# A change to a kernel

A Trainium2 kernel in raw Bass. Each change is traced through the code before it is run; then its result is given, and at the end why.

## The inputs

From the reference program:

~~~python
D_MODEL = 1024
BATCH = 1
SEQ = 512
DEPTH = 2
CHUNK = 64
HEAD_DIM = 64
A_HEADS = 8
A_LEFT_CHUNKS = 8
A_BAND = (A_LEFT_CHUNKS + 1) * CHUNK
REL_CLIP = 128
A_WIDTH = A_HEADS * HEAD_DIM
B_HEADS = 8
B_KV_HEADS = 2
B_WINDOW = 128
B_LEFT_CHUNKS = B_WINDOW // CHUNK - 1
B_BAND = (B_LEFT_CHUNKS + 1) * CHUNK
B_WIDTH = B_HEADS * HEAD_DIM
B_KV_WIDTH = B_KV_HEADS * HEAD_DIM
N_BRANCHES = 2
IN_COLS = 3 * A_WIDTH + B_WIDTH + 2 * B_KV_WIDTH + N_BRANCHES * D_MODEL
D_FF = 2816
N_EXPERTS = 8
TOP_K = 2
D_FF_EXPERT = 1408
N_DENSE = (DEPTH + 1) // 2
N_MOE = DEPTH // 2
EPS = 1e-6
NEG_INF = -1e30
kernel_name = "hybrid_chunk_relpos_swa_sink_moe"
_drawn_inputs = setup_inputs
def setup_inputs(seed: int = 0) -> dict:
    key = jax.random.key(seed)
    ks = jax.random.split(key, 20)
    def nrm(k, shape, scale):
        return jax.random.normal(k, shape, jnp.float32) * scale
    return {
        "x": nrm(ks[0], (BATCH, SEQ, D_MODEL), 1.0),
        "norm_mix": 1.0 + nrm(ks[1], (DEPTH, D_MODEL), 0.05),
        "w_in": nrm(ks[2], (DEPTH, D_MODEL, IN_COLS), D_MODEL ** -0.5),
        "b_gate": nrm(ks[3], (DEPTH, N_BRANCHES * D_MODEL), 0.1),
        "rel_bias": nrm(ks[4], (DEPTH, A_HEADS, 2 * REL_CLIP + 1), 0.1),
        "sinks": nrm(ks[5], (DEPTH, B_HEADS), 0.5),
        "w_branch_a": nrm(ks[6], (DEPTH, A_WIDTH, D_MODEL), A_WIDTH ** -0.5),
        "w_branch_b": nrm(ks[7], (DEPTH, B_WIDTH, D_MODEL), B_WIDTH ** -0.5),
        "w_out": nrm(ks[8], (DEPTH, D_MODEL, D_MODEL), D_MODEL ** -0.5),
        "norm_ffn": 1.0 + nrm(ks[9], (DEPTH, D_MODEL), 0.05),
        "ffn_w_gate": nrm(ks[10], (N_DENSE, D_MODEL, D_FF), D_MODEL ** -0.5),
        "ffn_w_up": nrm(ks[11], (N_DENSE, D_MODEL, D_FF), D_MODEL ** -0.5),
        "ffn_w_down": nrm(ks[12], (N_DENSE, D_FF, D_MODEL), D_FF ** -0.5),
        "w_router": nrm(ks[13], (N_MOE, D_MODEL, N_EXPERTS), D_MODEL ** -0.5),
        "moe_w_gate": nrm(ks[14], (N_MOE, N_EXPERTS, D_MODEL, D_FF_EXPERT), D_MODEL ** -0.5),
        "moe_w_up": nrm(ks[15], (N_MOE, N_EXPERTS, D_MODEL, D_FF_EXPERT), D_MODEL ** -0.5),
        "moe_w_down": nrm(ks[16], (N_MOE, N_EXPERTS, D_FF_EXPERT, D_MODEL), D_FF_EXPERT ** -0.5),
        "norm_final": 1.0 + nrm(ks[17], (D_MODEL,), 0.05),
    }
def setup_inputs(seed=0):
    import zlib
    import numpy as np
    out = dict(_drawn_inputs(seed))
    spreads = {}
    factors = {'b_gate': 3.989, 'rel_bias': 2.921, 'sinks': 3.804}
    for name, (base, spread) in spreads.items():
        noise = np.random.default_rng([zlib.crc32(name.encode()), seed]).standard_normal(out[name].shape)
        drawn = base * np.exp(spread * noise) if base else spread * noise
        out[name] = __import__('jax').numpy.asarray(drawn.astype(out[name].dtype))
    for name, factor in factors.items():
        out[name] = (out[name] * factor).astype(out[name].dtype)
    return out
~~~

## The kernel

This version passes the check below. Parts that the changes do not touch are left out, as marked.

~~~python
from contextlib import ExitStack
import concourse.bass as bass
from concourse import mybir
F32 = mybir.dt.float32
F32R = mybir.dt.float32r
BF16 = mybir.dt.bfloat16
U32 = mybir.dt.uint32
I32 = mybir.dt.int32
ALU = mybir.AluOpType
ACT = mybir.ActivationFunctionType
AX = mybir.AxisListType
P = 128
D = 1024
T = 512
DEPTH = 2
KD = D // P
TT = T // P
HEADS = 8
HD = 64
D_FF = 2816
KF = D_FF // P
EPS = 1e-6
SCALE = HD ** -0.5
REL = 3 * P
REL_AT = (7, 9)
MASKED = -1e30
UNIT = 8 * P
RAW = 4
SPL = 2
N_PROJ, N_V, N_GATE, N_BR, N_OUT = 13, 5, 16, 8, 8
U_V = N_PROJ
U_GATE = U_V + N_V
U_BR = U_GATE + N_GATE
U_OUT = U_BR + N_BR
N_MIX = U_OUT + N_OUT
N_GU = 2 * KF
DOWN_TILES = (8, 8, 6)
N_DOWN = 3 * KD
N_FFN = N_GU + N_DOWN
MIX_START = (0, N_MIX + N_FFN)
FFN_START = N_MIX
STEPS = 2 * HEADS * TT
PLAIN = 3
FFN_END = FFN_START + N_GU
HALF_T = T // 2
PT_BLOCKS = 10
U_ROUTER = MIX_START[1] + N_MIX
EXPERTS = 8
D_FFE = 1408
KFE = D_FFE // P
CHUNKS = (4, 4, 3)
N_DOWN_E = KFE + 1
M_RAW, M_SPL = 12, 6
# ... lines 54 to 60 stand in the diff
LISTS = ROUNDS * EXPERTS * SLOTS
PAD_H, PAD_Y = T, 2 * T
LOOP_SLOT = 16
def build_kernel(nc, xT, g_mix, w_in, b_gate, rel_ext, sinks, w_a, w_b, w_out, g_ffn, w_gu, w_down, w_router,
                 moe_gu, moe_down, g_ffn_row, g_final_row, out):
    ctx = ExitStack()
    with ctx:
        def sb(name, shape, dt=F32, where=ctx):
            return where.enter_context(nc.sbuf_tensor(name, shape, dt))
        def sem(name):
            return ctx.enter_context(nc.semaphore(name))
        norm = sb("norm", [P, T])
        ident = sb("ident", [P, P])
        ones = sb("ones", [P, P])
        mean_of = sb("mean_of", [P, 1])
        warm = sb("warm", [P, 1])
        idle = sb("idle", [P, P], BF16)
        eps = sb("eps", [P, 1])
        root_ = sb("root_", [P, TT])
        rinv = sb("rinv", [P, 2 * DEPTH, TT])
        gains = sb("gains", [P, 2 * DEPTH, KD])
        rms_inv = sb("rms_inv", [P, T])
        dense = ExitStack()
        xs = sb("xs", [P, KD, T], F32, dense)
        h_hi = sb("h_hi", [P, KD, T], F32R, dense)
        h_lo = sb("h_lo", [P, KD, T], F32R, dense)
        raw = sb("raw", [P, RAW, UNIT], F32, dense)
        w_hi = sb("w_hi", [P, SPL, UNIT], F32R, dense)
        w_lo = sb("w_lo", [P, SPL, UNIT], F32R, dense)
        attn = ExitStack()
        gated_place = ExitStack()
        gates = sb("gates", [P, N_GATE, T], F32, gated_place)
        gated_place.close()
        merged_place = ExitStack()
        merged = sb("merged", [P, N_GATE, T], F32R, merged_place)
        merged_place.close()
        k_hi = sb("k_hi", [P, HEADS, T], F32R, attn)
        k_lo = sb("k_lo", [P, HEADS, T], F32R, attn)
        kb_hi = sb("kb_hi", [P, 2, T], F32R, attn)
        kb_lo = sb("kb_lo", [P, 2, T], F32R, attn)
        q_both = sb("q_both", [P, 2 * HEADS, T], F32R, attn)
        v_both = sb("v_both", [P, TT, 2 * N_V, P], F32R, attn)
        probs = sb("probs", [P, 2, T], F32, attn)
        pT_hi = sb("pT_hi", [P, PT_BLOCKS, P], F32R, attn)
        pT_lo = sb("pT_lo", [P, PT_BLOCKS, P], F32R, attn)
        bias = norm[:, 0:2 * P]
        bias_t = sb("bias_t", [P, 2, T + 1], F32, attn)
        y_other = sb("y_other", [P, T], F32, attn)
        y_sum = sb("y_sum", [P, T], F32, attn)
        alibi = sb("alibi", [P, 2 * P], F32, attn)
        far = sb("far", [P, DEPTH, HEADS], F32, attn)
        sink = sb("sink", [P, DEPTH, HEADS], F32, attn)
        nfar = sb("nfar", [P, DEPTH, HEADS], F32, attn)
        bg = sb("bg", [P, DEPTH, N_GATE], F32, attn)
        stat = sb("stat", [P, 6, 4], F32, attn)
        t_top = sb("t_top", [P, 3, 2, HALF_T], F32R, attn)
        attn.close()
        gated_full = ExitStack()
        full = sb("full", [P, KF, 2, T], F32, gated_full)
        gated_full.close()
        ffn = ExitStack()
        a_both = sb("a_both", [P, KF, 2, T], F32R, ffn)
        a_hi, a_lo = a_both[:, :, 0, :], a_both[:, :, 1, :]
        t_low = sb("t_low", [P, 9, 2, HALF_T], F32R, ffn)
        ffn.close()
        sums = (norm, y_other, y_sum)
        def t_split(t, k2):
            if t == 3:
                return [a_both[:, KF - 2 + part, k2, :].rearrange("p (b c) -> p b c", c=HALF_T) for part in range(2)]
            at = [4 * t + 2 * part + k2 for part in range(2)]
            return [t_low[:, i, :, :] if i < 9 else t_top[:, i - 9, :, :] for i in at]
        def h_full(k):
            return full[:, 6 + k, 0, :]
        def h_block(half, tokens):
            return full[:, 6 + 4 * half:10 + 4 * half, 0, tokens].rearrange("p (a b) c -> p a b c", b=2)
        def t_full(t):
            return full[:, 6 + 2 * t:8 + 2 * t, 1, :].rearrange("p a (b c) -> p a b c", c=HALF_T)
        def t_pair(t, k2):
            return full[:, 6 + 2 * t + k2, 1, :].rearrange("p (b c) -> p b c", c=HALF_T)
        routed = ExitStack()
        x_rows = sb("x_rows", [P, TT, D], F32, routed)
        h_rows = sb("h_rows", [P, TT, D], F32, routed)
        m_raw = sb("m_raw", [P, M_EARLY, UNIT], F32, routed)
        m_hi = sb("m_hi", [P, M_SPL - 1, UNIT], F32R, routed)
        m_lo = sb("m_lo", [P, M_SPL - 1, UNIT], F32R, routed)
        gf_row = sb("gf_row", [P, D], F32, routed)
        rt = sb("rt", [P, 14, TT, EXPERTS], F32, routed)
        r1 = sb("r1", [P, 12, TT], F32, routed)
        picks = sb("picks", [P, TT, EXPERTS], BF16, routed)
        before = sb("before", [P, P], BF16, routed)
        all_ones = sb("all_ones", [P, P], BF16, routed)
        spot = sb("spot", [P, 12, 2 * TT], F32, routed)
        entry = sb("entry", [P, 2 * TT, 2], F32, routed)
        zeros = sb("zeros", [1, D], F32, routed)
        numbers = sb("numbers", [P, P], F32, routed)
        in_column = sb("in_column", [P, 2 * TT, LISTS], F32, routed)
        row_hit = sb("row_hit", [P, 2 * TT, P], F32R, routed)
        entry_hit = sb("entry_hit", [P, 2 * TT, LISTS, 2], F32R, routed)
        lists = sb("lists", [P, LISTS, 2], U32, routed)
        last_row = sb("last_row", [P, SLOTS, TT], F32, routed)
        last_gate = sb("last_gate", [P, TT], F32, routed)
        tile_base = sb("tile_base", [P, TT], F32, routed)
        counts = sb("counts", [P, EXPERTS], I32, routed)
        most = sb("most", [P, 1], I32, routed)
        routed.close()
        dense.close()
        expert = ExitStack()
        m_raw_last = sb("m_raw_last", [P, UNIT], F32, expert)
        m_hi_last = sb("m_hi_last", [P, UNIT], F32R, expert)
        m_lo_last = sb("m_lo_last", [P, UNIT], F32R, expert)
        y_last_lo = sb("y_last_lo", [P, D], F32R, expert)
        xg = sb("xg", [P, SLOTS, D], F32, expert)
        xt = sb("xt", [P, KD, 4 * P], F32R, expert)
# ... lines 174 to 179 stand in the diff
        y_stage = sb("y_stage", [P, SLOTS, D], F32, expert)
        at_both = sb("at_both", [P, KFE, P], F32R, expert)
        expert.close()
        logits_T = y_stage[0:2 * EXPERTS, 0, 0:T]
        by_token = lambda tile: tile[:].rearrange("p f c -> p (f c)")[:, 0:T]
        y_other_half = m_other[:].rearrange("p i f c -> p (i f c)")[0:TAIL, 0:D]
        flat = lambda tile: tile[:].rearrange("p f c -> p (f c)")[:, 0:D]
        last_parts = ((flat(at_hi), flat(at_lo)), (flat(at_both), y_last_lo[:]))
        last_hit = row_hit[:].rearrange("p (s t) c -> p s t c", s=SLOTS)
        def raw_of(u):
            b = u % M_RAW
            return m_raw[:, b, :] if b < M_EARLY else h_rows[:, b - M_EARLY, :] if b < M_EARLY + TT else m_raw_last[:]
        def hi_of(u):
            return m_hi[:, u % M_SPL, :] if u % M_SPL < M_SPL - 1 else m_hi_last[:]
        def lo_part(u):
            return m_lo[:, u % M_SPL, :] if u % M_SPL < M_SPL - 1 else m_lo_last[:]
        def y_of(t, c):
            return raw_of(2 * M_RAW + 2 * t + c)
        h_dram = nc.dram_tensor("h_dram", [T + 1, D], F32, kind="Internal").ap()
        rel_rows = nc.dram_tensor("rel_rows", [DEPTH, HEADS, P, REL], F32, kind="Internal").ap()
        y_dram = nc.dram_tensor("y_dram", [2 * T, D], F32, kind="Internal").ap()
        y_more = nc.dram_tensor("y_more", [2 * T, D], F32, kind="Internal").ap()
        ps = ctx.enter_context(nc.psum_tensor("ps", [P, 8, T], F32))
        S_BANK, T_BANK, O_BANK, SUM_BANK = 2, 4, 6, 7
        SQ_BANK, IDLE_BANK = 2, 6
        UNIT_BANKS, LOGIT_BANK = (0, 1, 4, 5), 6
        raw_full = [sem(f"raw_full{i}") for i in range(RAW)]
        hi_ready, lo_ready = sem("hi_ready"), sem("lo_ready")
        unit_done = sem("unit_done")
        gains_in, small_in = sem("gains_in"), sem("small_in")
        x_in = [sem(f"x_in{k}") for k in range(KD)]
        basics, consts = sem("basics"), sem("consts")
        const_step = sem("const_step")
        drained_act, drained_dve = sem("drained_act"), sem("drained_dve")
        x_updated, squared, summed = sem("x_updated"), sem("squared"), sem("summed")
        mean_ready, norm_root, rinv_ready = (sem(n) for n in ("mean_ready", "norm_root", "rinv_ready"))
        rms_ready, h_hi_ready, h_lo_ready = sem("rms_ready"), sem("h_hi_ready"), sem("h_lo_ready")
        kq_scaled, kq_hi_ready = sem("kq_scaled"), sem("kq_hi_ready")
        gate_scaled, ffn_scaled = sem("gate_scaled"), sem("ffn_scaled")
        vT_scaled, vT_turned, v_hi_ready, v_lo_ready = sem("vT_scaled"), sem("vT_turned"), sem("v_hi_ready"), sem("v_lo_ready")
        bias_in, bias_masked, bias_ready = sem("bias_in"), sem("bias_masked"), sem("bias_ready")
        k_doubled = sem("k_doubled")
        scores_ready, nmax_ready = sem("scores_ready"), sem("nmax_ready")
        exp_ready, rcp_ready, probs_ready, sink_column = sem("exp_ready"), sem("rcp_ready"), sem("probs_ready"), sem("sink_column")
        pT_ready, pT_hi_ready, pT_lo_ready, pv_done = sem("pT_ready"), sem("pT_hi_ready"), sem("pT_lo_ready"), sem("pv_done")
        y_moved, y_added, y_hi_ready, y_lo_ready = sem("y_moved"), sem("y_added"), sem("y_hi_ready"), sem("y_lo_ready")
        gated, merged32, merged_hi, merged_lo = sem("gated"), sem("merged32"), sem("merged_hi"), sem("merged_lo")
        silu_ready, act_ready, a_hi_ready, a_lo_ready = sem("silu_ready"), sem("act_ready"), sem("a_hi_ready"), sem("a_lo_ready")
        seven_hi, seven_lo, seven_done, sums_ready = sem("seven_hi"), sem("seven_lo"), sem("seven_done"), sem("sums_ready")
        t_full_ready, t_hi_ready, t_lo_ready = sem("t_full_ready"), sem("t_hi_ready"), sem("t_lo_ready")
        p1_kept, seven_sums, seven_lo_pool = sem("p1_kept"), sem("seven_sums"), sem("seven_lo_pool")
        out_sent = sem("out_sent")
        m_full = [sem(f"m_full{i}") for i in range(M_RAW)]
        m_hi_ready, m_lo_ready, m_done = sem("m_hi_ready"), sem("m_lo_ready"), sem("m_done")
        rows_turned, rows_copied = sem("rows_turned"), sem("rows_copied")
        h32_ready = sem("h32_ready")
        logits_ready, logits_turned = sem("logits_ready"), sem("logits_turned")
        gap_ready, gap_exp = sem("gap_ready"), sem("gap_exp")
        route_consts, route_step, picks_ready, ranks_ready = sem("route_consts"), sem("route_step"), sem("picks_ready"), sem("ranks_ready")
        places_ready, lists_summed, lists_ready, counts_ready = sem("places_ready"), sem("lists_summed"), sem("lists_ready"), sem("counts_ready")
        pool_step = sem("pool_step")
        rows_in = sem("rows_in")
        zero_row_sent, h_row_sent = sem("zero_row_sent"), sem("h_row_sent")
        xg_in = [sem("xg_in0"), sem("xg_in1")]
        xt_turned, xt_hi_ready, xt_lo_ready = sem("xt_turned"), sem("xt_hi_ready"), sem("xt_lo_ready")
        m_silu_ready, m_act_ready = sem("m_silu_ready"), sem("m_act_ready")
        at_turned, at_hi_ready, at_lo_ready = sem("at_turned"), sem("at_hi_ready"), sem("at_lo_ready")
        y_copied = sem("y_copied")
        tail_clear, tail_moved, tail_summed, tail_up = sem("tail_clear"), sem("tail_moved"), sem("tail_summed"), sem("tail_up")
        y_sent = [sem("y_sent0"), sem("y_sent1")]
        stage_free = sem("stage_free")
        moe_done = sem("moe_done")
        rel_copied = [sem("rel_copied0"), sem("rel_copied1")]
        zero_sent, mix_open, premixed = sem("zero_sent"), sem("mix_open"), sem("premixed")
        y0_done = sem("y0_done")
        last_rows_ready, last_hi, last_lo, placed, kept = (sem(n) for n in ("last_rows_ready", "last_hi", "last_lo", "placed", "kept"))
        y_back = [sem(f"y_back{m}") for m in range(2 * TT)]
        mixed, mix_step, sq_ready, root_ready, inv_ready, scaled, act_out, dve_out = sem("mixed"), sem("mix_step"), sem("sq_ready"), sem("root_ready"), sem("inv_ready"), sem("scaled"), sem("act_out"), sem("dve_out")
        N_SMALL = 5
        def expert_units():
            for c, nb in enumerate(CHUNKS):
# ... lines 261 to 269 left out
        CHUNK_END = {c: {w: max(u for u, x in enumerate(UNITS) if x[0] == w and x[1] == c) for w in ("gate", "up")}
                     for c in range(len(CHUNKS))}
# ... lines 272 to 310 left out
        T_MOVES = 2 * len(CHUNKS) + 1
        def slot_columns(sl):
            return slice(TAIL, CAP) if sl == 0 else slice(0, TAIL)
        def x_part(part, sl):
            if sl == 0:
                return slice(P + part * P, 2 * P + part * P)
            return slice(3 * P, 3 * P + TAIL) if part else slice(P - TAIL, P)
        def at_parts(sl, c0, c1):
            if sl == 0:
                return at_hi[:, c0:c1, :], at_lo[:, c0:c1, :]
            return at_both[:, c0:c1, 0:TAIL], at_both[:, c0:c1, HALF:HALF + TAIL]
        def used_columns(of, sl):
            return of if sl == 0 else of[:, :, 0:TAIL]
# ... lines 324 to 550 left out
        def _(pool):
# ... lines 552 to 717 left out
            def where_used(p, sl, second_round, move):
                rows = (P, TAIL)[sl]
# ... lines 720 to 727 left out
            def gather(p, second_round=False):
                for sl in range(SLOTS):
# ... lines 730 to 733 left out
                    if p == 0:
                        rows_in_slot((P, TAIL)[sl])
# ... lines 736 to 785 left out
        def _(act_):
# ... lines 787 to 1050 left out
            def section(i, first, slots, last=False):
                def low_columns(which, bank, nb):
                    A.activation(m_other[:, which, 0:nb, 0:TAIL], ps[:, bank:bank + nb, CAP + P:2 * CAP], ACT.Copy)
                    A.activation(m_other[:, which, 0:nb, TAIL:CAP], ps[:, bank:bank + nb, CAP:CAP + P], ACT.Copy).then_inc(tail_moved, 1)
# ... lines 1055 to 1059 left out
                for u in range(M_UNITS):
# ... lines 1061 to 1064 left out
                    for c in range(len(CHUNKS)):
                        if u == CHUNK_END[c]["up"] and slots > 1:
                            if c:
                                A.wait_ge(tail_up, i * len(CHUNKS) + (len(CHUNKS) * first + c))
                            low_columns(1, UP_BANKS[c], CHUNKS[c])
# ... lines 1070 to 1072 left out
                    for c in range(len(CHUNKS)):
                        nb, w = CHUNKS[c], CHUNKS[c] * P
                        if u == CHUNK_END[c]["gate"]:
                            if slots > 1:
                                if c == 0:
                                    A.wait_ge(y_copied, i * SLOTS + (SLOTS * first + SLOTS))
                                else:
                                    A.wait_ge(tail_summed, i * len(CHUNKS) + (len(CHUNKS) * first + c))
                                low_columns(0, GATE_BANKS[c], nb)
                                A.wait_ge(tail_summed, i * len(CHUNKS) + (len(CHUNKS) * first + c + 1))
# ... lines 1083 to 1086 left out
                    if u in TURNED_AT:
                        c = TURNED_AT[u]
                        nb = CHUNKS[c]
# ... lines 1090 to 1106 left out
                if slots > 1:
                    A.activation(y_other_half,
                                 ps[HALF:HALF + TAIL, Y_BANKS[1]:Y_BANKS[1] + 2, :].rearrange("p b c -> p (b c)"),
# ... lines 1110 to 1151 left out
        def _(V):
# ... lines 1153 to 1515 left out
            link(V.scalar_tensor_tensor(out=row, in0=rounds, scalar=-float(TAIL), in1=row, op0=ALU.mult, op1=ALU.add))
# ... lines 1517 to 1552 left out
            tail_row = sums[0:TAIL, SLOTS * LAST + 1, 0:1].to_broadcast([TAIL, TT])
            link(V.memset(last_row[:, 1, :], -1.0))
            V.tensor_tensor(last_row[0:TAIL, 1, :], tile_base[0:TAIL, :], tail_row, ALU.add)
            V.tensor_tensor(last_row[HALF:HALF + TAIL, 1, :], tile_base[0:TAIL, :], tail_row, ALU.add)
# ... lines 1557 to 1576 left out
            def section(i, first, slots, last=False):
                moves0 = T_MOVES * first
                for u in range(M_UNITS):
                    for c in range(len(CHUNKS)):
                        nb, w = CHUNKS[c], CHUNKS[c] * P
# ... lines 1582 to 1585 left out
                        if u == CHUNK_END[c]["up"] and slots > 1:
# ... lines 1587 to 1591 left out
                            V.wait_ge(tail_up, i * len(CHUNKS) + (len(CHUNKS) * first + c + 1))
# ... lines 1593 to 1605 left out
                    if u in TURNED_AT:
                        c = TURNED_AT[u]
                        nb = CHUNKS[c]
# ... lines 1609 to 1615 left out
                if last:
# ... lines 1617 to 1621 left out
                    if slots == 1:
                        V.sem_inc(tail_summed, len(CHUNKS))
                        V.sem_inc(tail_up, len(CHUNKS))
                    return
                if slots > 1:
                    V.wait_ge(stage_free, i * SLOTS + (SLOTS * first + 2))
                    V.wait_ge(tail_moved, i * T_MOVES + (moves0 + T_MOVES))
                    V.tensor_tensor(y_stage[0:TAIL, 1, :], ps[0:TAIL, Y_BANKS[1]:Y_BANKS[1] + 2, :].rearrange("p b c -> p (b c)"),
                                    y_other_half, ALU.add).then_inc(y_copied, 1)
                else:
                    V.sem_inc(tail_summed, len(CHUNKS))
                    V.sem_inc(tail_up, len(CHUNKS))
# ... lines 1634 to 1700 left out
        def _(E):
# ... lines 1702 to 2043 left out
            def one_pass(i, first, slots, turn_next=True, opening=False, following=None):
# ... lines 2045 to 2052 left out
                def turn_act(c):
                    E.wait_ge(m_act_ready, i * 6 + (6 * first + SLOTS + 2 * c + SLOTS))
                    E.wait_ge(at_lo_ready, i * 6 + (6 * first + 2 * c + SLOTS))
                    for b in range(CHUNKS[c]):
# ... lines 2057 to 2065 left out
                def feature_products(u):
                    what, c, j, cols = UNITS[u]
                    bank = (GATE_BANKS if what == "gate" else UP_BANKS)[c]
                    for k in (2 * j, 2 * j + 1):
                        for b in range(CHUNKS[c]):
                            at = (k % 2) * (cols // 2) + b * P
                            E.matmul(ps[:, bank + b, 0:2 * CAP], hi_of(u)[:, at:at + P], xt[:, k, P - TAIL:3 * P + TAIL],
                                     start=k == 0, stop=False)
                            mm = E.matmul(ps[:, bank + b, 0:CAP], lo_part(u)[:, at:at + P], xt[:, k, P - TAIL:2 * P], start=False, stop=k == KD - 1)
# ... lines 2075 to 2094 left out
                for u, (what, c, j, cols) in enumerate(UNITS):
# ... lines 2096 to 2100 left out
                    if what != "down":
                        if j == 0 and c and slots == 1:
                            E.wait_ge(m_silu_ready if what == "gate" else m_act_ready, i * 6 + (6 * first + SLOTS + 2 * c))
                        if j == 0 and c and slots > 1:
                            E.wait_ge(tail_summed if what == "gate" else tail_up, i * len(CHUNKS) + (len(CHUNKS) * first + c))
# ... lines 2106 to 2110 left out
                    else:
                        for sl, f, part in down_turns(u - DOWN0, slots):
                            if f == 0 and sl:
                                E.wait_ge(tail_up, i * len(CHUNKS) + (len(CHUNKS) * (first + 1)))
# ... lines 2115 to 2128 left out
                        if u == TURN_LAST and slots > 1:
                            E.sem_inc(at_turned, SLOTS * len(CHUNKS))
                        if u in TURN_X and turn_next:
                            if u == TURN_X[0] and slots == 1:
                                E.wait_ge(m_silu_ready, i * 6 + (6 * first + SLOTS + 2 * len(CHUNKS)))
                            elif u == TURN_X[0]:
                                E.wait_ge(tail_summed, i * len(CHUNKS) + (len(CHUNKS) * (first + 1)))
                            else:
                                E.wait_ge(at_lo_ready, i * 6 + (6 * first + SLOTS + 2 * len(CHUNKS)))
# ... lines 2138 to 2247 left out
~~~

## The check

Each version is built for the chip and then run in the instruction-level simulator with its race detector on. The run must end, and the outputs must be finite and agree with the reference within bounds. A version can fail by a data race, a semaphore race, a deadlock, NaN or inf, wrong values, a read of memory that it has not written, or a refusal by the build. The simulator fills memory that was never written with NaN and refuses most reads of bytes that still belong to an earlier tile. The race detector takes semaphore waits and drains, with what follows from them, as order. Queue order serves between TensorE's matmuls and transposes, except in the row-tile case below; on another engine it does not order a compute instruction's write after an earlier compute instruction's read, whatever the distance. It also counts as data races, when nothing orders them, two engines on one PSUM bank and 32-partition quadrant, reads included; two matmuls from different row tiles of one tiling mode into one bank and quadrant; and two Pool instructions in which different Q7 cores both read or both write the same 16 partitions, the cores being counted from each operand's start partition. A wait on an engine's compute instruction covers its earlier compute instructions. Most reads of SBUF or PSUM bytes last written under another tensor's name are refused, padding included.

## Change 1, to the kernel above

~~~diff
--- before.py
+++ after.py
@@ -54,7 +54,7 @@
 M_UNITS = 8 * len(CHUNKS) + N_DOWN_E
 M_EARLY = 7
 SLOTS = 2
-TAIL = 32
+TAIL = 16
 HALF = P // 2
 CAP = P + TAIL
 ROUNDS = -(-T // CAP)
@@ -174,6 +174,7 @@
         m_silu = sb("m_silu", [P, CHUNKS[0], CAP], F32, expert)
         m_act = sb("m_act", [P, CHUNKS[0], CAP], F32, expert)
         m_other = sb("m_other", [P, 2, CHUNKS[0], CAP], F32, expert)
+        sb("tail_pad", [P, 4 * CHUNKS[0] * (HALF // 2 - TAIL)], F32, expert)
         at_hi = sb("at_hi", [P, KFE, P], F32R, expert)
         at_lo = sb("at_lo", [P, KFE, P], F32R, expert)
         sb("expert_pad", [P, D - P], F32, expert)
~~~

### Trace

1. Hunk 1: `TAIL` 32 → 16. Through it `CAP` 160 → 144 and `ROUNDS`. It touches widths of `m_silu`, `m_act`, `m_other`, the gate and up columns of PSUM, the `xt` window, slot-1 rows and columns, and the `-float(TAIL)` ranking. Hunk 2: a new unnamed-in-code tensor `tail_pad` after `m_other`, 4·4·(32−16) = 256 fp32 per partition. No semaphore or wait is edited.

2. Derived constants. `ROUNDS = -(-T // CAP)`: before, 512/160 rounds up to 4; after, 512/144 rounds up to 4. `LISTS = 4*8*2 = 64` in both. So `in_column`, `entry_hit` and `lists` keep their shapes. Four rounds hold 576 entries, above the 512 tokens one expert can receive.

3. Does the expert layout move? The three tensors have 4·CAP·(1+1+2) = 16·CAP fp32: 2560 before, 2304 after. The pad adds 256, giving 2560. `at_hi`, `at_lo`, `y_stage` and `at_both` therefore keep their addresses; only `m_act` and `m_other` start earlier, by 256 and 512 bytes, inside the same span. Total space is unchanged.

4. Do the flat views still fit? `y_other_half` takes 0:1024 of 2·4·144 = 1152. `by_token` takes 0:512; on a [4, 144] tile that is 576. Both fit, in bounds. `tail_pad` is never named, so nothing reads it.

5. Feature products. The hi matmul reads `xt[:, k, P - TAIL:3 * P + TAIL]` = 112:400, 288 columns, into `0:2 * CAP` = 0:288. The lo matmul reads 112:256, 144 columns, into 0:144. Shapes agree, and 288 fp32 fit one 2 KiB bank. For k = 0, 1, ... 7 the hi product starts at k = 0 and the lo product stops at k = 7.

6. Who writes that window? `x_part(0,0)` is 128:256, `x_part(1,0)` 256:384, `x_part(0,1)` 112:128, `x_part(1,1)` 384:400. The union is exactly 112:400, with no gap. The order is tail-hi, main-hi, main-lo, tail-lo.

7. `low_columns` moves 272:288 into `m_other[..., 0:16]` and 144:272 into 16:144: widths 16 and 128 on both sides. Thus the tail-lo product lands under tail-hi and main-lo under main-hi. `slot_columns` gives 16:144 and 0:16, which matches. All columns of a used block are covered before the addition.

8. Activation side: slot 1 uses `at_both[:, c0:c1, 0:16]` and 64:80. `HALF` stays 64, so the lo half starts at PSUM partition 64, a legal quadrant start, and `ps[HALF:HALF + TAIL, ...]` is 64:80. The final sum reads `ps[0:TAIL]` and `y_other_half`, both of 16 partitions, with one PSUM input.

9. Columns 16:64 of `at_both` lie between the two written parts; before, the gap was 32:64. Does a stationary read cross it unwritten? A gap existed already at 32 and a semaphore `tail_clear` exists, but the clearing line and the down matmul are left out. If a clear starts at a literal 32, columns 16:32 would not be cleared; no printed line shows that, so the question stays open.

10. Quadrants: 16 rows lie in the same 32-partition quadrants, 0 and 2, as 32 rows did. By the Trainium skill's PSUM page, matmul bits and collisions go by bank and quadrant, so ownership does not change. Reads of 16 partitions at 0 and 64 still take the first and third quadrant.

11. Pool: `rows_in_slot((P, TAIL)[sl])` and `where_used` take 16 rows. On the visible lines no new overlap between cores arises.

12. Ranking: `row = row - 16*rounds` is parametrised along with CAP. The last expert: `V.memset(last_row[:, 1, :], -1.0)` fills all partitions, then 0:16 and 64:80 are written, so partitions 16:64 stay −1 and hit nothing. The memset is followed through `link` before the two adds.

13. Smaller CAP may send an expert with 145–160 tokens to a further round. Counts average 512·2/8 = 128. The semaphore targets count sections and slots (`T_MOVES`, `SLOTS`, `len(CHUNKS)`), not rows, so the values waited for do not depend on TAIL. An extra round takes the existing runtime path; the `slots == 1` branches post `tail_summed` and `tail_up` by 3 each.

14. Weighing: every printed width is consistent and the pad preserves addresses. The riskiest access is the read across `at_both` columns 16:64, whose clear is not printed; the riskiest new write, `m_other` 0:TAIL and TAIL:CAP, is closed by the `low_columns` slices. The forecast is that it passes, with a hidden literal 32 as the main doubt.

Verdict before the run: it passes the check (chance of passing: 66 in 100).

### Result

The version passed the check. It also gave the right result on a Trainium2 chip.

## Why change 1 passed

A near version failed with a data race:

~~~text
RaceCondition: Single-core race (core 0)
WRITE(y_stage) without proper synchronization with prior op WRITE(raw) which is Activation instruction #803, but this WRITE is only synchronized with Activation instructions through #801.
Prior Instruction I-5143 : ACT Activation out=[dt.float32@raw_set+3584:[[4096, 128], [1, 512]]] in=[dt.float32@xs_set+3584:[[4096, 128], [1, 512]], 0, dt.float32@gains_set+31:[[32, 128], [1, 1]], 0] func=ActivationFunctionType.Copy  update:S[h32_ready]++1
[cut]
~~~

From that version to this one:

~~~diff
--- before.py
+++ after.py
@@ -175,4 +175,5 @@
         m_act = sb("m_act", [P, CHUNKS[0], CAP], F32, expert)
         m_other = sb("m_other", [P, 2, CHUNKS[0], CAP], F32, expert)
+        sb("tail_pad", [P, 4 * CHUNKS[0] * (HALF // 2 - TAIL)], F32, expert)
         at_hi = sb("at_hi", [P, KFE, P], F32R, expert)
         at_lo = sb("at_lo", [P, KFE, P], F32R, expert)
~~~

The riskiest point is the address of `y_stage`, not the narrower tail. Laid out in the printed order and counted in fp32 from the start of `xs`, `raw` takes 12288:16384 and `w_hi` starts at 16384. The `expert` tensors start again at 0 after `dense.close()`: `xt` ends at 10240 and `m_silu`, `m_act` and `m_other` take 16·144 = 2304. With the 256 of `tail_pad` the sum is again 2560, so `at_hi` starts at 12800 and `y_stage` at 16512, which is 128 past the end of `raw`. The kernel before the change had the same address, from 16·160.

Without the pad `y_stage` starts at 16256 and covers the last 128 elements of `raw`. Activation #803 writes `raw_set+3584`, 512 elements, so 3584:4096 of `raw`, and these include them. The write of `y_stage` was ordered only after #801. It is likely the one through `logits_T`, since the message prints only the prior instruction.

The line `sb("tail_pad", ...)` therefore prevents the race by address; no wait orders the pair. The rule comes from the code's layout and the message: two tensors that share bytes need an order between their writers, also where both are on one engine, as here.

The trace in hindsight. The forecast was right. Step 3 decided it: 2304 + 256 = 2560, so `at_hi`, `y_stage` and `at_both` keep their addresses. It stopped there, without asking which older tensor lies below `y_stage`; the margin to the end of `raw` is 128 fp32, and the trace named other accesses as the riskiest. 

The doubt in step 9 about columns 16:64 of `at_both` is settled: the run met no unwritten read, NaN or wrong value, and the chip gave the right result. Step 9 rested on left-out lines. The extra round in step 13 was partly a guess, since the lines that choose rounds are not printed; whether these inputs took one is not shown.

To carry over. When a constant shrinks tensors in a stack that reuses the bytes of closed tensors, add up the addresses of every later tensor and check which old tensor each now covers and whether a wait or a drain orders the new tensor's writes after the old one's writes and reads.
